# First PEER head: query projection, key scores and top-k choice split into two halves across the tensor, scalar and vector engines

A Trainium2 kernel in raw Bass, reviewed for correctness before it was run.

## The reference

~~~python
import math
import jax, jax.numpy as jnp
from jax import lax
import numpy as np
D_MODEL = 2048
BATCH = 1
SEQ = 256
DEPTH = 1
CHUNK = 64
SB_HEADS = 8
SB_HEAD_DIM = 128
SB_WIDTH = SB_HEADS * SB_HEAD_DIM
SB_QBLOCK = 128
HG_HEADS = 8
HG_KEY_DIM = 128
HG_VAL_DIM = 128
HG_WIDTH = HG_HEADS * HG_KEY_DIM
HG_VWIDTH = HG_HEADS * HG_VAL_DIM
RMS_EPS = 1e-6
PEER_HEADS = 8
PEER_HALF = 128
PEER_QDIM = 2 * PEER_HALF
N_KEYS = 128
N_EXPERTS = N_KEYS * N_KEYS
PEER_TOPK = 16
PEER_TOKBLOCK = 128
DEEPNORM_ALPHA = (2.0 * DEPTH) ** 0.25
DEEPNORM_BETA = (8.0 * DEPTH) ** -0.25
LN_EPS = 1e-5
IN_SIZES = (SB_WIDTH, SB_WIDTH, SB_WIDTH,
            HG_WIDTH, HG_WIDTH, HG_VWIDTH, HG_VWIDTH,
            D_MODEL, D_MODEL)
IN_OFFSETS = tuple(int(v) for v in np.cumsum(IN_SIZES)[:-1])
D_IN = int(sum(IN_SIZES))
kernel_name = "hybrid_sb_hgrn2_peer_deepnorm_block"
def layer_norm(x, g, b):
    xf = x.astype(jnp.float32)
    mu = jnp.mean(xf, axis=-1, keepdims=True)
    var = jnp.mean(jnp.square(xf - mu), axis=-1, keepdims=True)
    y = (xf - mu) * lax.rsqrt(var + LN_EPS) * g.astype(jnp.float32) + b.astype(jnp.float32)
    return y.astype(x.dtype)
def split_heads(t, n_heads):
    bsz, seq, _ = t.shape
    return t.reshape(bsz, seq, n_heads, -1).transpose(0, 2, 1, 3)
def merge_heads(t):
    bsz, nh, seq, d = t.shape
    return t.transpose(0, 2, 1, 3).reshape(bsz, seq, nh * d)
def stick_breaking_attention(q, k, v):
    seq = q.shape[2]
    scale = 1.0 / math.sqrt(q.shape[-1])
    outs = []
    for blk in range(seq // SB_QBLOCK):
        start = blk * SB_QBLOCK
        end = start + SB_QBLOCK
        z = jnp.einsum('bhqd,bhkd->bhqk', q[:, :, start:end], k[:, :, :end]) * scale
        t_pos = start + jnp.arange(SB_QBLOCK)
        s_pos = jnp.arange(end)
        mask = s_pos[None, :] < t_pos[:, None]
        log_1mb = jnp.where(mask, jax.nn.log_sigmoid(-z), 0.0)
        tail = lax.cumsum(log_1mb, axis=3, reverse=True) - log_1mb
        w = jnp.where(mask, jnp.exp(jax.nn.log_sigmoid(z) + tail), 0.0)
        outs.append(jnp.einsum('bhqk,bhkd->bhqd', w, v[:, :, :end]))
    return jnp.concatenate(outs, axis=2)
def hgrn2_chunk_scan(q, k, log_f, v):
    bsz, nh, seq, dk = q.shape
    dv = v.shape[-1]
    nc = seq // CHUNK
    def to_chunks(t):
        return t.reshape(bsz, nh, nc, CHUNK, t.shape[-1]).transpose(2, 0, 1, 3, 4)
    causal = jnp.tril(jnp.ones((CHUNK, CHUNK), dtype=bool))
    def step(state, inp):
        qc, kc, lfc, vc = inp
        b = jnp.cumsum(lfc, axis=2)
        diff = b[:, :, :, None, :] - b[:, :, None, :, :]
        decay = jnp.exp(jnp.where(causal[:, :, None], diff, -jnp.inf))
        scores = jnp.einsum('bhtd,bhsd,bhtsd->bhts', qc, kc, decay)
        o = (jnp.einsum('bhts,bhse->bhte', scores, vc)
             + jnp.einsum('bhtd,bhde->bhte', qc * jnp.exp(b), state))
        b_last = b[:, :, -1:, :]
        new_state = (jnp.exp(b_last[:, :, 0, :])[..., None] * state
                     + jnp.einsum('bhsd,bhse->bhde', kc * jnp.exp(b_last - b), vc))
        return new_state, o
    init = jnp.zeros((bsz, nh, dk, dv), jnp.float32)
    _, o = lax.scan(step, init, (to_chunks(q), to_chunks(k), to_chunks(log_f), to_chunks(v)))
    return o.transpose(1, 2, 0, 3, 4).reshape(bsz, nh, seq, dv)
def hybrid_mixer(h, w_in, lower_bound, hg_norm_g, w_branch_a, w_branch_b, w_out):
    f32 = jnp.float32
    proj = h @ w_in
    sb_q, sb_k, sb_v, hg_q, hg_f, hg_i, hg_g, gate_a, gate_b = jnp.split(proj, IN_OFFSETS, axis=-1)
    a_out = stick_breaking_attention(split_heads(sb_q, SB_HEADS).astype(f32),
                                     split_heads(sb_k, SB_HEADS).astype(f32),
                                     split_heads(sb_v, SB_HEADS).astype(f32))
    a_out = merge_heads(a_out).astype(h.dtype)
    lb = lower_bound.astype(f32).reshape(HG_HEADS, 1, HG_KEY_DIM)
    fgate = lb + (1.0 - lb) * jax.nn.sigmoid(split_heads(hg_f, HG_HEADS).astype(f32))
    o = hgrn2_chunk_scan(split_heads(hg_q, HG_HEADS).astype(f32), 1.0 - fgate, jnp.log(fgate),
                         split_heads(hg_i, HG_HEADS).astype(f32))
    o = o * lax.rsqrt(jnp.mean(jnp.square(o), axis=-1, keepdims=True) + RMS_EPS)
    b_out = (merge_heads(o) * hg_norm_g.astype(f32)
             * jax.nn.silu(hg_g.astype(f32))).astype(h.dtype)
    merged = jax.nn.sigmoid(gate_a) * (a_out @ w_branch_a) + jax.nn.sigmoid(gate_b) * (b_out @ w_branch_b)
    return merged @ w_out
def peer_ffn(h, w_q, sub_keys, u_tab, v_tab):
    bsz, seq, d = h.shape
    n_tok = bsz * seq
    hf = h.reshape(n_tok, d)
    q = (hf @ w_q).reshape(n_tok, PEER_HEADS, 2, PEER_HALF).astype(jnp.float32)
    half_scores = jnp.einsum('thpd,hpnd->thpn', q, sub_keys.astype(jnp.float32))
    s_top, i_top = lax.top_k(half_scores, PEER_TOPK)
    cand = (s_top[:, :, 0, :, None] + s_top[:, :, 1, None, :]).reshape(n_tok, PEER_HEADS, -1)
    cand_idx = (i_top[:, :, 0, :, None] * N_KEYS + i_top[:, :, 1, None, :]).reshape(n_tok, PEER_HEADS, -1)
    best, pos = lax.top_k(cand, PEER_TOPK)
    expert_idx = jnp.take_along_axis(cand_idx, pos, axis=-1)
    gates = jax.nn.softmax(best, axis=-1).astype(h.dtype)
    n_blk = n_tok // PEER_TOKBLOCK
    def block(args):
        xb, ib, gb = args
        act = jnp.einsum('td,thkd->thk', xb, u_tab[ib])
        w = gb * jax.nn.gelu(act, approximate=False)
        return jnp.einsum('thk,thkd->td', w, v_tab[ib])
    out = lax.map(block, (hf.reshape(n_blk, PEER_TOKBLOCK, d),
                          expert_idx.reshape(n_blk, PEER_TOKBLOCK, PEER_HEADS, PEER_TOPK),
                          gates.reshape(n_blk, PEER_TOKBLOCK, PEER_HEADS, PEER_TOPK)))
    return out.reshape(bsz, seq, d)
def setup_inputs(seed: int = 0) -> dict:
    key = jax.random.key(seed)
    ks = jax.random.split(key, 20)
    def nrm(k, shape, scale):
        return jax.random.normal(k, shape, jnp.float32) * scale
    L = DEPTH
    return {
        "x": nrm(ks[0], (BATCH, SEQ, D_MODEL), 1.0),
        "c": nrm(ks[1], (BATCH, D_MODEL), 1.0),
        "w_ada": nrm(ks[2], (L, D_MODEL, 6 * D_MODEL), 0.5 * D_MODEL ** -0.5),
        "b_ada": nrm(ks[3], (L, 6 * D_MODEL), 0.01),
        "w_in": nrm(ks[4], (L, D_MODEL, D_IN), D_MODEL ** -0.5),
        "hg_lb_logits": nrm(ks[5], (DEPTH + 1, HG_WIDTH), 0.1),
        "hg_norm_g": 1.0 + nrm(ks[6], (L, HG_VWIDTH), 0.02),
        "w_branch_a": nrm(ks[7], (L, SB_WIDTH, D_MODEL), SB_WIDTH ** -0.5),
        "w_branch_b": nrm(ks[8], (L, HG_VWIDTH, D_MODEL), HG_VWIDTH ** -0.5),
        "w_out": nrm(ks[9], (L, D_MODEL, D_MODEL), DEEPNORM_BETA * D_MODEL ** -0.5),
        "ln1_g": 1.0 + nrm(ks[10], (L, D_MODEL), 0.02),
        "ln1_b": nrm(ks[11], (L, D_MODEL), 0.02),
        "peer_wq": nrm(ks[12], (L, D_MODEL, PEER_HEADS * PEER_QDIM), D_MODEL ** -0.5),
        "peer_subkeys": nrm(ks[13], (L, PEER_HEADS, 2, N_KEYS, PEER_HALF), PEER_HALF ** -0.5),
        "peer_u": nrm(ks[14], (L, N_EXPERTS, D_MODEL), D_MODEL ** -0.5),
        "peer_v": nrm(ks[15], (L, N_EXPERTS, D_MODEL), DEEPNORM_BETA),
        "ln2_g": 1.0 + nrm(ks[16], (L, D_MODEL), 0.02),
        "ln2_b": nrm(ks[17], (L, D_MODEL), 0.02),
    }
def reference(x, c, w_ada, b_ada, w_in, hg_lb_logits, hg_norm_g, w_branch_a, w_branch_b, w_out,
              ln1_g, ln1_b, peer_wq, peer_subkeys, peer_u, peer_v, ln2_g, ln2_b):
    lower_bounds = jnp.cumsum(jax.nn.softmax(hg_lb_logits.astype(jnp.float32), axis=0), axis=0)
    cond = jax.nn.silu(c)
    for layer in range(DEPTH):
        mod = cond @ w_ada[layer] + b_ada[layer]
        shift1, scale1, gate1, shift2, scale2, gate2 = [m[:, None, :] for m in jnp.split(mod, 6, axis=-1)]
        h = x * (1.0 + scale1) + shift1
        y = hybrid_mixer(h, w_in[layer], lower_bounds[layer], hg_norm_g[layer],
                         w_branch_a[layer], w_branch_b[layer], w_out[layer])
        x = layer_norm(DEEPNORM_ALPHA * x + (1.0 + gate1) * y, ln1_g[layer], ln1_b[layer])
        h = x * (1.0 + scale2) + shift2
        y = peer_ffn(h, peer_wq[layer], peer_subkeys[layer], peer_u[layer], peer_v[layer])
        x = layer_norm(DEEPNORM_ALPHA * x + (1.0 + gate2) * y, ln2_g[layer], ln2_b[layer])
    return x
_drawn_inputs = setup_inputs
def setup_inputs(seed=0):
    import zlib
    import numpy as np
    out = dict(_drawn_inputs(seed))
    spreads = {}
    factors = {'hg_norm_g': 3.181, 'ln2_g': 2.899, 'ln2_b': 2.826}
    for name, (base, spread) in spreads.items():
        noise = np.random.default_rng([zlib.crc32(name.encode()), seed]).standard_normal(out[name].shape)
        drawn = base * np.exp(spread * noise) if base else spread * noise
        out[name] = __import__('jax').numpy.asarray(drawn.astype(out[name].dtype))
    for name, factor in factors.items():
        out[name] = (out[name] * factor).astype(out[name].dtype)
    return out
~~~

## The kernel before

This version passed the check below.

Parts that the change does not touch are left out, as marked.

~~~python
import itertools
import math
from contextlib import ExitStack, contextmanager
import numpy as np
import concourse.bass as bass
from concourse import mybir
F32 = mybir.dt.float32
U32 = mybir.dt.uint32
ALU = mybir.AluOpType
ACT = mybir.ActivationFunctionType
AX_X = mybir.AxisListType.X
ds = bass.ds
P = 128
TOKENS = 256
BLOCKS = TOKENS // P
D_MODEL = 2048
KT = D_MODEL // P
HEADS = 8
HEAD_DIM = 128
COLS = 256
PAIRS = HEADS * HEAD_DIM // COLS
CHUNK = KT * COLS
BRANCH_KT = HEADS * HEAD_DIM // P
LEVELS = 7
ADA_COLS = 4096
TOPK = 16
SLOTS = HEADS * TOPK
N_KEYS = 128
U_RING, V_RING = 5, 5
DENSE = 32
FIRST_DENSE = N_KEYS - DENSE
GATHERED = FIRST_DENSE * N_KEYS
BATCH = 512 // DENSE
BATCHES = TOKENS // BATCH
MASKS = 8
QUADS = 4
GROUP = P // QUADS
QCOLS = D_MODEL // QUADS
ALPHA = 2.0 ** 0.25
LN_EPS = 1e-5
RMS_EPS = 1e-6
Z_SCALE = 1.0 / math.sqrt(HEAD_DIM)
LOWEST = -3.0e38
EARLY_PAIRS = 3
EARLY_TILES = EARLY_PAIRS * 2 * COLS // P
EARLY_STEPS = KT // 2
MOD_COLS = 4 * P
V_BANKS, V_SLOTS, V_TURNS = (7, 2, 2, 2), (0, 1, 2, 2), (0, 0, 0, 1)
# ... lines 49 to 51 left out
GATES = D_MODEL // COLS
OUT0 = GATE0 + 3 * GATES
QUERY0 = OUT0 + D_MODEL // COLS
N_CHUNKS = QUERY0 + D_MODEL // COLS
C_IDENT = 0
C_ONES = C_IDENT + P
C_LATER = C_ONES + P
C_BEFORE = C_LATER + P
C_LEVELS = C_BEFORE + 3 * P
C_IOTA = C_LEVELS + 8 * P
C_SAME = C_IOTA + N_KEYS
C_MEAN = C_SAME + GROUP
C_END = C_MEAN + P
# ... lines 65 to 104 left out
def block_kernel(nc, consts, x_rows, x_t, cond_cols, ada_early, ada_late, bias_cols, bias_late, w_early, weights, lb_logits, norm_gain,
                 ln_rows, subkeys_t, expert_u, expert_v, dense_u, x_mid, out):
    with ExitStack() as ctx:
        def sb(name, shape, dt=F32):
            return ctx.enter_context(nc.sbuf_tensor(name, shape, dt))
        def sem(name):
            return ctx.enter_context(nc.semaphore(name))
# ... lines 112 to 179 left out
        WORK = 5088
# ... lines 181 to 201 left out
        at[0] = 0
        sk = part(2048).rearrange("p (c n) -> p c n", c=2 * HEADS)
        pq_t = [part(512) for _ in range(2)]
        out_term = pq_t[0].rearrange("p (b n) -> p b n", b=BLOCKS)
        rest = part(256).rearrange("p (c n) -> p c n", c=2)
        cand = part(256).rearrange("p (a c) -> p a c", a=TOPK)
# ... lines 208 to 216 left out
        expert = sb("expert", [P, BLOCKS, SLOTS], U32)
        late = pq_t[0][:, 0:256].rearrange("p (c n) -> p c n", c=2)
        act = [part(TOPK) for _ in range(2)]
        gel_q, wgt_q = part(TOPK), part(TOPK)
        gates_left = part(BLOCKS * SLOTS).rearrange("p (b s) -> p b s", b=BLOCKS)
        gates_q = part(BLOCKS * SLOTS).rearrange("p (b s) -> p b s", b=BLOCKS)
        col_t = part(TOKENS)
        distance = [pq_t[1][:, n * N_KEYS:(n + 1) * N_KEYS] for n in range(2)]
        raw_act = [pq_t[0][:, n * TOKENS:(n + 1) * TOKENS] for n in range(2)]
        products = [xr[:, 1], sk.rearrange("p c n -> p (c n)")]
        expert_q = sb("expert_q", [P, BLOCKS, SLOTS], U32)
        ps = ctx.enter_context(nc.psum_tensor("ps", [P, 8, 512], F32))
# ... lines 229 to 233 left out
        ada_used = [sem1(f"ada{s}_used") for s in range(2)]
        dve_step, act_step = sem("vector_steps"), sem("scalar_steps")
        early_loaded = [sem(f"early{s}_loaded") for s in range(2)]
        early_used = [sem1(f"early{s}_used") for s in range(2)]
        s_ones, s_first_mod = sem("ones_ready"), sem("first_products_summed")
        s_cleared, s_zero, s_sig, s_cond = sem("sums_cleared"), sem("mod_rows_cleared"), sem("cond_exp"), sem("cond_ready")
        s_mod, s_modc, s_h = sem("mod_products"), sem("mod_cols_ready"), sem("h_ready")
        s_q, s_k, s_v, s_z, s_log = sem("q_ready"), sem("k_ready"), sem("v_ready"), sem("scores"), sem("log_ready")
        s_pen, s_tail, s_u, s_wexp, s_w = sem("penalty"), sem("tails"), sem("w_log"), sem("w_exp"), sem("w_ready")
        s_pv, s_at = sem("attn_products"), sem1("attn_ready")
        s_ef, s_f, s_lf, s_d, s_x2 = sem("f_exp"), sem("f_ready"), sem("f_log_ready"), sem("decay_logs"), sem("decay_exp")
        s_hq, s_hv, s_eg, s_g, s_x3 = sem("hq_ready"), sem("hv_ready"), sem("g_exp"), sem1("g_ready"), sem("factors")
        s_lv, s_lvr, s_sc = sem("level_products"), sem("levels_read"), sem1("hgrn_scores")
        s_cr, s_crr, s_o, s_rs = sem("cross_products"), sem("cross_ready"), sem("o_products"), sem("rstd_ready")
        s_on, s_tr, s_bt = sem("o_normed"), sem("o_transposed"), sem1("hgrn_ready")
        s_ea, s_eb, s_a, s_am, s_bm = sem1("ga_exp"), sem1("gb_exp"), sem("branch_a"), sem1("a_merged"), sem1("b_merged")
        s_mm, s_row, s_mg = sem("mod_row_products"), sem1("mod_rows_ready"), sem1("merged_ready")
        s_xr, s_ln, s_sk = sem("x_rows_loaded"), [sem("ln1_loaded"), sem("ln2_loaded")], sem("subkeys_loaded")
        s_cen = sem("rows_read")
        s_x1, s_mid, s_xq = sem("x_mid_ready"), sem("x_mid_stored"), sem("x_quads_loaded")
        s_mean, s_avg, s_dev, s_spread = sem("quad_means"), sem("row_means"), sem("quad_variances"), sem("row_variances")
        s_y, s_var, s_std, s_xn, s_fin = sem1("out_added"), sem("ln_var"), sem("ln_rstd"), sem("x_normed"), sem("rows_final")
        s_h2, s_h2p, s_h2t = sem("h2_ready"), sem("h2_transposed"), sem("h2t_ready")
        s_pq, s_ks, s_kept = sem("pq_ready"), sem("key_scores"), sem("scores_kept")
        s_sd, s_se, s_ex, s_gt = sem("soft_in"), sem("soft_exp"), sem("experts_ready"), sem("gates_ready")
        s_exq, s_gq, s_gl = sem("experts_in_quads"), sem("gates_in_quads"), sem("gathered_gates_ready")
        dense_loaded = [sem(f"dense{s}_loaded") for s in range(2)]
        dense_used = [sem1(f"dense{s}_used") for s in range(2)]
        s_dact, s_tok, s_slot = sem("dense_act_ready"), sem("choice_transposed"), sem("choice_by_slot")
        s_col, s_colv, s_rowm, s_gmm, s_dw = sem("col_masks_act"), sem("col_masks_dve"), sem("row_masks"), sem("gate_products"), sem("dense_weights")
        s_dv, s_raw = sem("dense_v_added"), sem1("raw_act_used")
        u_loaded = [sem(f"u{s}_loaded") for s in range(U_RING)]
        u_used = [sem1(f"u{s}_used") for s in range(U_RING)]
        v_loaded = [sem(f"v{s}_loaded") for s in range(V_RING)]
        v_used = [sem1(f"v{s}_used") for s in range(V_RING)]
        s_gel, s_wgt, s_out = sem("gelu_ready"), sem("spread_weights_ready"), sem("out_stored")
        block = ctx.enter_context(nc.Block())
        halves = [slice(0, D_MODEL // 2), slice(D_MODEL // 2, D_MODEL)]
        def wait_alone(engine, sem, value):
            engine.wait_ge(sem, value)
            engine.nop(nofuse=True)
        def wait_for_row(engine, row):
            engine.wait_ge(u_used[row % U_RING], 2 + row // U_RING)
        F_ATTN = (4, 4, 4, 4)
        F_HGRN = tuple(n + m * 2 for n, m in zip(F_ATTN, (1, 1, 1, 0)))
        F_GATE = tuple(n + PAIRS for n in F_HGRN)
        F_OUT = tuple(n + m * GATES for n, m in zip(F_GATE, (1, 1, 1, 0)))
        F_QUERY = tuple(n + 2 for n in F_OUT)
        F_END = tuple(n + m * 4 for n, m in zip(F_QUERY, (1, 1, 0, 0)))
        FIRST_MASKS = 5
        FIRST_BESIDE = 8
# ... lines 285 to 289 left out
        def shares(steps, count):
            return {step: range(i * count // len(steps), (i + 1) * count // len(steps)) for i, step in enumerate(steps)}
        BEFORE_MASKS = 20
        DENSE_U_AT = shares(dense_steps[0], 4 * BEFORE_MASKS)
        for step, pieces in shares(dense_steps[1], 4 * (DENSE - BEFORE_MASKS)).items():
            DENSE_U_AT[step] = [4 * BEFORE_MASKS + i for i in pieces]
        DENSE_V_AT = shares(v_steps, 4 * DENSE)
        TOKENS_AT = shares(mask_steps, TOKENS)
        SOFT_AT = {choice_steps[4 * k - 2]: k for k in range(3, BLOCKS * HEADS)}
        BATCHES_OF_HEADS = [(0, 0, 1), (0, 1, 4), (0, 4, HEADS), (1, 0, HEADS)]
        QUADS_AT = {choice_steps[11]: ("experts", 1), choice_steps[14]: ("gates", 1), choice_steps[27]: ("experts", 2),
                    choice_steps[30]: ("gates", 2), (5, 1): ("experts", 3), (5, 2): ("gates", 3)}
        ACT_DELAY, MIX_DELAY = 2, 6
        GELU_AT, MIXED_AT, DONE_TOKENS = {}, {}, {}
# ... lines 304 to 308 left out
        WEIGH_AT, DONE_TILES = {}, {}
        for step in row_order[:row_order.index((HEADS, TOPK - 1)) + 1]:
            if step in mask_steps and mask_steps.index(step) >= MIX_DELAY and mask_steps.index(step) % 4 == MIX_DELAY % 4:
                WEIGH_AT[step] = mixed
                DONE_TILES[mixed] = done
# ... lines 314 to 318 left out
        DONE_TILES[mixed] = done
        assert done == DENSE and mixed == BATCHES - 1, (done, mixed)
        @block.sync
        def _(sp):
# ... lines 323 to 350 left out
            sp.wait_ge(s_mg, 1 + GATES)
            sp.dma_start(sk, subkeys_t).then_inc(s_sk, 16)
            stream(4, QUERY0, range(2), F_QUERY)
            for s in range(2):
# ... lines 355 to 358 left out
            for a in range(DENSE, 2 * DENSE):
                sp.wait_ge(dense_used[a % 2], 1 + a // 2)
                sp.dma_start(dense_slot[a % 2], expert_v[GATHERED + (a - DENSE) * P:GATHERED + (a - DENSE + 1) * P, :])\
                    .then_inc(dense_loaded[a % 2], 16)
            sp.wait_ge(s_mid, 16 * BLOCKS)
            for j in range(QUADS):
                sp.dma_start(xq[j * GROUP:(j + 1) * GROUP].rearrange("t b g c -> t (b g) c"),
                             x_mid.rearrange("(a t) (j c) -> j t a c", t=GROUP, j=QUADS)[j]).then_inc(s_xq, 16)
            sp.wait_ge(s_gmm, TOKENS)
            for j in range(QUADS):
                sp.dma_start(ln2q[j * GROUP:(j + 1) * GROUP], ln_rows[2:4, j * QCOLS:(j + 1) * QCOLS].partition_broadcast(GROUP))\
# ... lines 370 to 377 left out
        def _(pool):
# ... lines 379 to 394 left out
            pool.dma_start(ln1, ln_rows[0:2, :].partition_broadcast(P)).then_inc(s_ln[0], 16)
            def gather_row(table, indices, n, e, slots, row_used, row_loaded):
                row = n * TOPK + e
                ring = len(slots)
# ... lines 399 to 408 left out
            for b in range(BLOCKS):
                pool.wait_ge(s_x1, b + 1)
                pool.dma_start(x_mid[b * P:(b + 1) * P, :], xr[:, b]).then_inc(s_mid, 16)
            wait_alone(pool, s_ex, 1)
            for e in range(TOPK):
# ... lines 414 to 432 left out
        def _(act_e):
# ... lines 434 to 449 left out
            def q_copy(pair, bank):
                run(qk_t[:, pair, 0], ps[:, bank, :].rearrange("p (h t) -> p h t", h=2), ACT.Copy, scale=Z_SCALE).then_inc(s_q, 1)
            def v_copy(pair):
                act_e.wait_ge(used[V_SLOTS[pair]], 1 + F_ATTN[V_SLOTS[pair]] + V_TURNS[pair] + 1)
                run(v_rows, ps[:, V_BANKS[pair], :].rearrange("p (b n) -> p b n", b=2), ACT.Copy).then_inc(s_v, 1)
            act_e.wait_ge(s_first_mod, 1)
            for pair in (0, 2, 1):
                q_copy(pair, 2 * pair)
            v_copy(0)
            for pair in range(PAIRS):
# ... lines 460 to 465 left out
                act_e.wait_ge(s_pv, pair + 1)
                run(attn_t[:, 2 * pair:2 * pair + 2, :], ps[:, 7, :].rearrange("p (h t) -> p h t", h=2), ACT.Copy).then_inc(s_at, 1)
                if pair == EARLY_PAIRS - 1:
                    act_e.wait_ge(used[0], 1 + F_ATTN[0] + 2)
# ... lines 470 to 472 left out
            with me.loop(PAIRS, 5) as i:
# ... lines 474 to 478 left out
                act_e.wait_ge(used[1], i + (1 + F_HGRN[1] + 1))
                run(hq_t, ps[:, 1, :], ACT.Copy).then_inc(s_hq, 1)
                act_e.wait_ge(s_d, i + 1)
                run(decay[:, 0:4], decay[:, 0:4], ACT.Exp).then_inc(s_x2, 1)
                run(decay[:, 4:8], decay[:, 4:8], ACT.Exp).then_inc(s_x2, 1)
                act_e.wait_ge(used[2], i + (1 + F_HGRN[2] + 1))
                run(hv_rows, ps[:, 2, :].rearrange("p (b n) -> p b n", b=2), ACT.Copy).then_inc(s_hv, 1)
                act_e.wait_ge(s_cr, i + 1)
                run(cross_t, ps[:, 2, 0:256].rearrange("p (h t) -> p h t", h=2), ACT.Copy).then_inc(s_crr, 1)
                act_e.wait_ge(s_o, i + 1)
                for m in range(4):
# ... lines 490 to 503 left out
            for n in range(12):
                act_e.wait_ge(s_mm, n + 1)
                run(mod_rows[:, n * 512:(n + 1) * 512], ps[:, 5 + n % 2, :], ACT.Copy).then_inc(s_row, 1)
            act_e.wait_ge(s_mm, 13)
            run(gate2q, ps[:, 5, :], ACT.Identity, bias=1.0).then_inc(s_row, 1)
# ... lines 509 to 529 left out
            def gelu(n):
# ... lines 531 to 533 left out
                to_quads(lambda k, g: gel_q[k * GROUP:(k + 1) * GROUP, g * QUADS:(g + 1) * QUADS],
                         lambda k, g: act[n % 2][g * GROUP:(g + 1) * GROUP, k * QUADS:(k + 1) * QUADS], ACT.Gelu).then_inc(s_gel, 1)
            def to_quads(target, source, function):
                for k in range(QUADS):
                    for g in range(QUADS):
                        last = run(target(k, g), source(k, g), function)
                        if k * QUADS + g < QUADS * QUADS - 1:
                            me.step(last)
                return last
            def batch_to_quads(target, source, i):
                b, first, end = BATCHES_OF_HEADS[i]
                grouped = target[:, b, :].rearrange("p (h g q) -> p h g q", h=HEADS, g=QUADS)
                by_slot = source[:, b, :].rearrange("p (h k q) -> p h k q", h=HEADS, k=QUADS)
                return to_quads(lambda k, g: grouped[k * GROUP:(k + 1) * GROUP, first:end, g, :],
                                lambda k, g: by_slot[g * GROUP:(g + 1) * GROUP, first:end, k, :], ACT.Copy)
            def experts_to_quads(i):
                b, _, end = BATCHES_OF_HEADS[i]
# ... lines 551 to 560 left out
            def dense_gelu(a):
                done = DONE_TOKENS[a]
                act_e.wait_ge(dense_used[a % 2], 2 + a // 2)
                if a == 16:
                    act_e.wait_ge(s_ex, HEADS)
                    wait_for_row(act_e, 3 * TOPK - 1)
                if done < TOKENS:
                    last = run(dense_act[a // 16][:, a % 16, done:TOKENS], ps[:, 4 + a % 2, done:TOKENS], ACT.Gelu)
                if done:
                    if done < TOKENS:
                        me.step(last)
                    earlier = sum(DONE_TOKENS[x] > 0 for x in range(a - 1))
                    act_e.wait_ge(s_raw, 1 + earlier)
                    last = run(raw_act[a % 2][:, 0:done], ps[:, 4 + a % 2, 0:done], ACT.Gelu)
                last.then_inc(s_dact, 1)
            def choice_by_slot(b):
                t = slice(b * P, (b + 1) * P)
                act_e.wait_ge(s_tok, b + 1)
                run(row_t[:, t], ps[:, 6, 0:P], ACT.Copy)
                run(col_t[:, t], ps[:, 6, P:2 * P], ACT.Copy)
                run(minus_col_t[:, t], ps[:, 6, P:2 * P], ACT.Copy, scale=-1.0)
                run(gate_t[:, t], ps[:, 6, 2 * P:3 * P], ACT.Copy)
                run(minus_gate_t[:, t], ps[:, 6, 2 * P:3 * P], ACT.Copy, scale=-1.0).then_inc(s_slot, 1)
            def mask_cols(t):
                if t >= MASKS:
                    act_e.wait_ge(s_gmm, t - MASKS + 1)
                act_e.wait_ge(s_slot, t // P + 1)
                me.link(run(distance[t // 2 % 2], keys, ACT.Abs, bias=minus_col_t[:, t:t + 1]))
                run(col_mask[:, t % MASKS], distance[t // 2 % 2], ACT.Relu, bias=gate_t[:, t:t + 1], scale=minus_gate_t[:, t:t + 1])\
                    .then_inc(s_col, 1)
            for h in range(HEADS):
                s = h % 2
                act_e.wait_ge(used[s], 1 + F_QUERY[s] + h // 2 + 1)
                run(pq_t[s], ps[:, 6 + s, :], ACT.Copy).then_inc(s_pq, 1)
                act_e.wait_ge(s_ks, h + 1)
                if h == 0:
                    act_e.wait_ge(s_mid, 16 * BLOCKS)
                for b in range(BLOCKS):
                    last = run(kept_scores[b][:, 2 * h:2 * h + 2, :],
                               ps[:, 4 + b, s * 2 * N_KEYS:(s + 1) * 2 * N_KEYS].rearrange("p (c n) -> p c n", c=2), ACT.Copy)
                last.then_inc(s_kept, 1)
                if h == 0:
                    soft_exp(0)
                if h == 1:
                    experts_to_quads(0)
                if h == 4:
                    soft_exp(1)
                    gates_to_quads(0)
                    gelu(0)
                if h == 6:
                    soft_exp(2)
            for n in range(1, BLOCKS * HEADS):
                for e in range(TOPK):
                    if (n, e) in SOFT_AT:
                        nc.scalar.preload_act_table_set("natural_log_exp_and_others")
                        soft_exp(SOFT_AT[n, e])
                        nc.scalar.preload_act_table_set("gelu_and_others")
                    if (n, e) in QUADS_AT:
                        of, i = QUADS_AT[n, e]
                        (experts_to_quads if of == "experts" else gates_to_quads)(i)
                    if n == FIRST_MASKS and e == 0:
                        for b in range(BLOCKS):
                            choice_by_slot(b)
                    for a in GELU_AT.get((n, e), ()):
                        dense_gelu(a)
                    for t in TOKENS_AT.get((n, e), ()):
                        if t % 2 == 0:
                            mask_cols(t)
                    if n == BLOCKS * HEADS - 1 and e == 6:
                        nc.scalar.preload_act_table_set("natural_log_exp_and_others")
                        rstd_of_groups(0, 0, QUADS)
# ... lines 632 to 636 left out
        LEVEL_BANKS = (3, 5, 0, 3)
        @block.tensor
        def _(pe):
            mm = nc.tensor.matmul
            def project_t(bank, slot, rhs, tiles=KT, first=0, halves=range(2)):
                for c in halves:
                    for k in range(tiles):
                        last = mm(ps[:, bank, c * TOKENS:(c + 1) * TOKENS], ring[slot][:, first + k, c * P:(c + 1) * P],
                                  rhs[:, k, :], start=(k == 0), stop=(k == tiles - 1))
                return last
            def project_rows(bank, slot, lhs, blocks=range(BLOCKS)):
                for b in blocks:
                    for k in range(KT):
                        last = mm(ps[:, bank, b * COLS:(b + 1) * COLS], lhs[:, k, b * P:(b + 1) * P],
                                  ring[slot][:, k, :], start=(k == 0), stop=(k == KT - 1))
                return last
            pe.wait_ge(s_ones, 1)
            for g in range(EARLY_STEPS):
                pe.wait_ge(used[(2 * g + 1) % 4], 2 + (2 * g + 1) // 4)
                for j in range(4):
                    last = mm(ps[:, 6 + g % 2, j:j + 1], mod_sum[g % 2][:, j * P:(j + 1) * P], one_col, start=True, stop=True)
                last.then_inc(s_mod, 1)
                pe.wait_ge(early_loaded[g % 2], (g // 2 + 1) * 16)
                for k in range(2):
                    pe.wait_ge(s_h, 2 * g + k + 1)
                    for c in range(EARLY_TILES):
                        first, end = g == 0 and k == 0, g == EARLY_STEPS - 1 and k == 1
                        last = mm(ps[:, c // 2, c % 2 * TOKENS:(c % 2 + 1) * TOKENS], early_slot[g % 2][:, k, c * P:(c + 1) * P],
                                  h_t[:, 2 * g + k, :], start=first and c % 2 == 0, stop=end, skip_group_check=True)
# ... lines 666 to 712 left out
            tails(2)
            project_t(0, 0, h_t, halves=[1]).then_inc(used[0], 1)
            attend(2)
            pe.wait_ge(loaded[1], (F_ATTN[1] + 2) * 16)
# ... lines 717 to 727 left out
            with pe.Fori(0, PAIRS) as i:
# ... lines 729 to 761 left out
                last.then_inc(s_o, 1)
                project_t(7, 3, h_t, halves=[1]).then_inc(used[3], 1)
                pe.wait_ge(s_on, i + 1)
                for m in range(4):
# ... lines 766 to 780 left out
            def spread_mod_rows(which):
                for n in which:
                    if n > 1:
                        pe.wait_ge(s_row, n)
                    if n == 12:
# ... lines 786 to 789 left out
                        continue
                    mm(ps[:, 5 + n % 2, :], ones, mod_rows[:, n * 512:(n + 1) * 512], start=True, stop=True).then_inc(s_mm, 1)
            for s in range(2):
                pe.wait_ge(ada_used[s], 1 + KT)
# ... lines 794 to 813 left out
            def weigh_row(n, e):
# ... lines 815 to 817 left out
                for j in range(QUADS):
                    last = mm(ps[j * GROUP:(j + 1) * GROUP, n // HEADS * QUADS + g, :], spread_w[n % 2][:, e, :],
                              v_slot[row % V_RING][:, j * QCOLS:(j + 1) * QCOLS],
                              start=n % HEADS == 0 and e % QUADS == 0, stop=False, skip_group_check=True)
                last.then_inc(v_used[row % V_RING], 1)
            def mean_of_quads(turn, groups, column, source, ready, done):
                pe.wait_ge(ready, turn + 1)
                for a in groups:
                    last = mm(ps[:, a, column:column + 1], mean_quads, source[:, a:a + 1], start=True, stop=True, skip_group_check=True)
                last.then_inc(done, 1)
            def means(turn, groups):
# ... lines 829 to 831 left out
            def dense_u_piece(i):
# ... lines 833 to 838 left out
                for k in range(4 * q, 4 * q + 4):
                    last = mm(ps[:, 4 + a % 2, 0:TOKENS], tile[:, k, :], h2_t[:, k, :], start=k == 0, stop=k == KT - 1)
                if q == 3:
                    last.then_inc(dense_used[a % 2], 1)
            def dense_v_piece(i):
# ... lines 844 to 847 left out
                for r in range(2 * q, 2 * q + 2):
                    for j in range(QUADS):
                        last = mm(ps[j * GROUP:(j + 1) * GROUP, r, :], dense_act[a // 16][:, a % 16, r * GROUP:(r + 1) * GROUP],
                                  dense_slot[t % 2][:, j * QCOLS:(j + 1) * QCOLS], start=False, stop=False, skip_group_check=True)
                if i == 4 * DENSE - 1:
                    last.then_inc(s_dv, 1)
                elif q == 3:
                    last.then_inc(dense_used[t % 2], 1)
            def transpose_choice(b):
                if b:
                    pe.wait_ge(s_slot, b)
                for c in range(2):
                    nc.tensor.transpose(ps[:, 6, c * P:(c + 1) * P], halves_of[:, c, b, :], ident)
                nc.tensor.transpose(ps[:, 6, 2 * P:3 * P], gates[:, b, :], ident).then_inc(s_tok, 1)
            def spread_gates(t):
                i = t // BATCH
                if t % BATCH == 0:
                    pe.wait_ge(s_rowm, i + 1)
                    if i > 1:
                        pe.wait_ge(s_dw, i - 1)
                if t % 2 == 0:
                    pe.wait_ge(s_col, t // 2 + 1)
                else:
                    pe.wait_ge(s_colv, t // 2 + 1)
                mm(ps[:, 6 + i % 2, t % BATCH * DENSE:(t % BATCH + 1) * DENSE], col_mask[:, t % MASKS], row_mask[i % 2][:, t % BATCH, :],
                   start=True, stop=True, skip_group_check=True).then_inc(s_gmm, 1)
            for h in range(HEADS):
                s = h % 2
                pe.wait_ge(loaded[s], (F_QUERY[s] + h // 2 + 1) * 16)
                for i in range(4):
                    for k in range(8 * (i % 2), 8 * (i % 2) + 8):
                        last = mm(ps[:, 6 + s, i // 2 * TOKENS:(i // 2 + 1) * TOKENS], ring[s][:, k, i // 2 * P:(i // 2 + 1) * P],
                                  h2_t[:, k, :], start=k == 0, stop=k == KT - 1)
                    if i == 3:
                        last.then_inc(used[s], 1)
                    if h == HEADS - 2 and i == 0:
                        pe.wait_ge(s_wgt, 1)
                    if h >= HEADS - 2:
                        weigh_row(0, 4 * (h - HEADS + 2) + i)
                pe.wait_ge(s_pq, h + 1)
                if h > 1:
                    pe.wait_ge(s_kept, h - 1)
                for b in range(BLOCKS):
                    for c in range(2):
                        last = mm(ps[:, 4 + b, (2 * s + c) * N_KEYS:(2 * s + c + 1) * N_KEYS],
                                  pq_t[s][:, c * TOKENS + b * P:c * TOKENS + (b + 1) * P], sk[:, 2 * h + c, :], start=True, stop=True)
                last.then_inc(s_ks, 1)
            pe.wait_ge(s_kept, HEADS)
            for n in range(1, BLOCKS * HEADS + 1):
                pe.wait_ge(s_wgt, n)
                if n == FIRST_MASKS:
                    pe.wait_ge(s_gt, BLOCKS * HEADS)
                    for b in range(BLOCKS):
                        transpose_choice(b)
                    pe.wait_ge(s_slot, BLOCKS)
                if n == HEADS + 1:
                    pe.wait_ge(s_dw, BATCHES)
                for e in range(FIRST_BESIDE if n == 1 else 0, TOPK):
                    weigh_row(n - 1, e)
                    for i in DENSE_U_AT.get((n, e), ()):
                        dense_u_piece(i)
                    for t in TOKENS_AT.get((n, e), ()):
                        spread_gates(t)
                    for i in DENSE_V_AT.get((n, e), ()):
                        dense_v_piece(i)
                    if n == BLOCKS * HEADS - 2 and e == 13:
                        means(0, range(QUADS))
                    if n == BLOCKS * HEADS - 1 and e == 4:
                        variances(0, range(QUADS))
                    if n == BLOCKS * HEADS and e >= QUADS and e % QUADS == 1:
                        means(e // QUADS, [QUADS + e // QUADS - 1])
                    if n == BLOCKS * HEADS and e >= QUADS and e % QUADS == 3:
                        variances(e // QUADS, [QUADS + e // QUADS - 1])
            means(QUADS, [BLOCKS * QUADS - 1])
            variances(QUADS, [BLOCKS * QUADS - 1])
        @block.vector
        def _(dve):
# ... lines 925 to 942 left out
            for g in range(EARLY_STEPS):
# ... lines 944 to 946 left out
                for a in range(2):
# ... lines 948 to 951 left out
                    for r in range(KT // 2):
                        factor = cond[:, a * KT // 2 + r:a * KT // 2 + r + 1]
                        if a == 0 and r == 0:
                            row = v.tensor_scalar(total, tile[:, r], factor, None, ALU.mult)
                        else:
# ... lines 957 to 1089 left out
            for i in range(2):
                for s in range(4):
                    dve.wait_ge(used[s], i + (1 + F_OUT[s] + 1))
                    dve.wait_ge(s_y, i * 4 + (1 + s))
                    c = slice((i * 4 + s) * COLS, (i * 4 + s + 1) * COLS)
                    for b in range(BLOCKS):
                        last = v.scalar_tensor_tensor(out=y[:, b], in0=gate1[:, c], scalar=1.0, in1=ps[:, s, b * COLS:(b + 1) * COLS],
# ... lines 1097 to 1126 left out
                dve.wait_ge(s_xn, b + 1)
                me.link(v.tensor_tensor(xr[:, b], xr[:, b], ln1[:, 0], ALU.mult))
                v.tensor_tensor(xr[:, b], xr[:, b], ln1[:, 1], ALU.add).then_inc(s_x1, 1)
            def spread(a, n):
                return a.unsqueeze(2).to_broadcast([P, n, TOPK])
            def best8(values, source):
                for value, scores in zip(values, source):
                    me.step(v.max(value[:, 0:8], scores))
                wait_alone(dve, *me.reached())
            def strike(values, indices, source, reduced):
                for j in range(len(source)):
                    me.step(v.max_index(indices[j][:, 0:8], values[j][:, 0:8], source[j]))
                    me.step(v.match_replace(reduced[j], values[j][:, 0:8], source[j], LOWEST))
                wait_alone(dve, *me.reached())
            def next8(values, indices, reduced):
                for value, left in zip(values, reduced):
                    me.step(v.max(value[:, 8:16], left))
                wait_alone(dve, *me.reached())
                for j in range(len(reduced)):
                    me.step(v.max_index(indices[j][:, 8:16], values[j][:, 8:16], reduced[j]))
                me.settle()
            def choice(k):
                b, h = k // HEADS, k % HEADS
                own = slice(h * TOPK, (h + 1) * TOPK)
                wait_alone(dve, s_kept, h + 1)
                values, indices = [top_v[:, c] for c in range(2)], [top_i[:, c] for c in range(2)]
                source, left = [kept_scores[b][:, 2 * h + c, :] for c in range(2)], [rest[:, c] for c in range(2)]
                best8(values, source)
                strike(values, indices, source, left)
                next8(values, indices, left)
                yield
                me.step(v.tensor_copy(top_if, top_i[:]))
                me.step(v.tensor_tensor(cand, spread(top_v[:, 0], TOPK), top_v[:, 1].unsqueeze(1).to_broadcast([P, TOPK, TOPK]), ALU.add))
                wait_alone(dve, *me.reached())
                pairs, pairs_left = [cand.rearrange("p a c -> p (a c)")], [onehot[:, 0:256]]
                best8([best], pairs)
                strike([best], [pos[:]], pairs, pairs_left)
                yield
                next8([best], [pos[:]], pairs_left)
                v.tensor_scalar(gates[:, b, own], best, best[:, 0:1], None, ALU.subtract).then_inc(s_sd, 1)
                me.step(v.tensor_scalar(hilo[:, 0], pos[:], 4, None, ALU.logical_shift_right))
                me.link(v.tensor_scalar(hilo[:, 1], pos[:], 15, None, ALU.bitwise_and))
                me.link(v.tensor_copy(hilo_f, hilo[:].rearrange("p c k -> p (c k)")))
                me.link(v.tensor_tensor(onehot.rearrange("p (k a) -> p k a", a=TOPK), spread(hilo_f, 2 * TOPK),
                                        iota.unsqueeze(1).to_broadcast([P, 2 * TOPK, TOPK]), ALU.is_equal))
                yield
                for c in range(2):
                    half = onehot[:, c * 256:(c + 1) * 256].rearrange("p (k a) -> p k a", a=TOPK)
                    me.step(v.tensor_tensor(half, half, top_if[:, c].unsqueeze(1).to_broadcast([P, TOPK, TOPK]), ALU.mult))
                me.settle()
                me.link(v.tensor_reduce(halves_of[:, :, b, own], onehot.rearrange("p (c k a) -> p c k a", c=2, a=TOPK), AX_X, ALU.add))
                me.link(v.scalar_tensor_tensor(out=expert_f[:, 0:TOPK], in0=halves_of[:, 0, b, own], scalar=float(N_KEYS),
                                               in1=halves_of[:, 1, b, own], op0=ALU.mult, op1=ALU.add))
                v.tensor_copy(expert[:, b, own], expert_f[:, 0:TOPK]).then_inc(s_ex, 1)
            def normed_gates(k):
                b, h = k // HEADS, k % HEADS
                own = slice(h * TOPK, (h + 1) * TOPK)
                dve.wait_ge(s_se, k + 1)
                me.link(v.tensor_reduce(soft_sum, gates[:, b, own], AX_X, ALU.add))
# ... lines 1186 to 1190 left out
            def reduce_row(n, e):
                row = n * TOPK + e
                s = row % U_RING
                if n == 3 and e == 0:
                    dve.wait_ge(s_kept, HEADS)
                if row:
                    dve.wait_ge(u_used[(row - 1) % U_RING], 2 + (row - 1) // U_RING)
# ... lines 1198 to 1200 left out
            def weigh(n):
                b, h = n // HEADS, n % HEADS
                dve.wait_ge(s_gel, n + 1)
                dve.wait_ge(s_gq, 1 + next(i for i, (c, first, end) in enumerate(BATCHES_OF_HEADS) if c == b and first <= h < end))
                me.link(v.tensor_tensor(wgt_q, gel_q, gates_q[:, b, h * TOPK:(h + 1) * TOPK], ALU.mult))
                if n > 1:
# ... lines 1207 to 1293 left out
            for _ in range(4):
                next(picks)
            dve.wait_ge(s_mid, 16 * BLOCKS)
            block0 = block0_rows()
            for n in range(BLOCKS * HEADS):
# ... lines 1299 to 1330 left out
def kernel(x, c, w_ada, b_ada, w_in, hg_lb_logits, hg_norm_g, w_branch_a, w_branch_b, w_out,
# ... lines 1332 to 1373 left out
    args = [nc.dram_tensor(n, a.shape, F32, kind="ExternalInput").ap() for n, a in arrays.items()]
    out = nc.dram_tensor("out", (TOKENS, D_MODEL), F32, kind="ExternalOutput").ap()
    x_mid = nc.dram_tensor("x_mid", (TOKENS, D_MODEL), F32, kind="Internal").ap()
# ... lines 1377 to 1380 left out
~~~

## The change

The change shortens the path from the second-stage activations to the first expert gathers. For head 0, the scalar engine copies the first half of the query out of PSUM while the tensor engine projects the second half. The first sub-key scores then run between two pieces of that projection, and the vector engine starts its top-16 search on them before the second scores exist. Four new semaphores carry the half-steps; heads 1 to 7 keep the old order.

~~~diff
--- before.py
+++ after.py
@@ -254,8 +254,9 @@
         s_mean, s_avg, s_dev, s_spread = sem("quad_means"), sem("row_means"), sem("quad_variances"), sem("row_variances")
         s_y, s_var, s_std, s_xn, s_fin = sem1("out_added"), sem("ln_var"), sem("ln_rstd"), sem("x_normed"), sem("rows_final")
         s_h2, s_h2p, s_h2t = sem("h2_ready"), sem("h2_transposed"), sem("h2t_ready")
         s_pq, s_ks, s_kept = sem("pq_ready"), sem("key_scores"), sem("scores_kept")
+        s_half, s_pq_half, s_ks_half, s_first = sem("query_half"), sem("pq_half_ready"), sem("key_scores_half"), sem("first_scores_kept")
         s_sd, s_se, s_ex, s_gt = sem("soft_in"), sem("soft_exp"), sem("experts_ready"), sem("gates_ready")
         s_exq, s_gq, s_gl = sem("experts_in_quads"), sem("gates_in_quads"), sem("gathered_gates_ready")
         dense_loaded = [sem(f"dense{s}_loaded") for s in range(2)]
         dense_used = [sem1(f"dense{s}_used") for s in range(2)]
@@ -587,19 +588,35 @@
                 act_e.wait_ge(s_slot, t // P + 1)
                 me.link(run(distance[t // 2 % 2], keys, ACT.Abs, bias=minus_col_t[:, t:t + 1]))
                 run(col_mask[:, t % MASKS], distance[t // 2 % 2], ACT.Relu, bias=gate_t[:, t:t + 1], scale=minus_gate_t[:, t:t + 1])\
                     .then_inc(s_col, 1)
+            def keep(h, b, halves):
+                s = h % 2
+                return run(kept_scores[b][:, 2 * h + halves.start:2 * h + halves.stop, :],
+                           ps[:, 4 + b, (2 * s + halves.start) * N_KEYS:(2 * s + halves.stop) * N_KEYS].rearrange("p (c n) -> p c n", n=N_KEYS),
+                           ACT.Copy)
+            def first_scores():
+                act_e.wait_ge(s_half, 1)
+                run(pq_t[0][:, 0:TOKENS], ps[:, 6, 0:TOKENS], ACT.Copy).then_inc(s_pq_half, 1)
+                act_e.wait_ge(s_ks_half, 1)
+                act_e.wait_ge(s_mid, 16 * BLOCKS)
+                me.step(keep(0, 1, slice(0, 1)))
+                keep(0, 0, slice(0, 1)).then_inc(s_first, 1)
+                act_e.wait_ge(used[0], 1 + F_QUERY[0] + 1)
+                run(pq_t[0][:, TOKENS:2 * TOKENS], ps[:, 6, TOKENS:2 * TOKENS], ACT.Copy).then_inc(s_pq, 1)
+                act_e.wait_ge(s_ks, 1)
+                keep(0, 0, slice(1, 2)).then_inc(s_first, 1)
+                keep(0, 1, slice(1, 2)).then_inc(s_kept, 1)
+            first_scores()
             for h in range(HEADS):
                 s = h % 2
-                act_e.wait_ge(used[s], 1 + F_QUERY[s] + h // 2 + 1)
-                run(pq_t[s], ps[:, 6 + s, :], ACT.Copy).then_inc(s_pq, 1)
-                act_e.wait_ge(s_ks, h + 1)
-                if h == 0:
-                    act_e.wait_ge(s_mid, 16 * BLOCKS)
-                for b in range(BLOCKS):
-                    last = run(kept_scores[b][:, 2 * h:2 * h + 2, :],
-                               ps[:, 4 + b, s * 2 * N_KEYS:(s + 1) * 2 * N_KEYS].rearrange("p (c n) -> p c n", c=2), ACT.Copy)
-                last.then_inc(s_kept, 1)
+                if h:
+                    act_e.wait_ge(used[s], 1 + F_QUERY[s] + h // 2 + 1)
+                    run(pq_t[s], ps[:, 6 + s, :], ACT.Copy).then_inc(s_pq, 1)
+                    act_e.wait_ge(s_ks, h + 1)
+                    for b in range(BLOCKS):
+                        last = keep(h, b, slice(0, 2))
+                    last.then_inc(s_kept, 1)
                 if h == 0:
                     soft_exp(0)
                 if h == 1:
                     experts_to_quads(0)
@@ -870,8 +887,14 @@
                 else:
                     pe.wait_ge(s_colv, t // 2 + 1)
                 mm(ps[:, 6 + i % 2, t % BATCH * DENSE:(t % BATCH + 1) * DENSE], col_mask[:, t % MASKS], row_mask[i % 2][:, t % BATCH, :],
                    start=True, stop=True, skip_group_check=True).then_inc(s_gmm, 1)
+            def score_half(h, c):
+                s = h % 2
+                for b in range(BLOCKS):
+                    last = mm(ps[:, 4 + b, (2 * s + c) * N_KEYS:(2 * s + c + 1) * N_KEYS],
+                              pq_t[s][:, c * TOKENS + b * P:c * TOKENS + (b + 1) * P], sk[:, 2 * h + c, :], start=True, stop=True)
+                return last
             for h in range(HEADS):
                 s = h % 2
                 pe.wait_ge(loaded[s], (F_QUERY[s] + h // 2 + 1) * 16)
                 for i in range(4):
@@ -879,19 +902,22 @@
                         last = mm(ps[:, 6 + s, i // 2 * TOKENS:(i // 2 + 1) * TOKENS], ring[s][:, k, i // 2 * P:(i // 2 + 1) * P],
                                   h2_t[:, k, :], start=k == 0, stop=k == KT - 1)
                     if i == 3:
                         last.then_inc(used[s], 1)
+                    if h == 0 and i == 1:
+                        last.then_inc(s_half, 1)
+                    if h == 0 and i == 2:
+                        pe.wait_ge(s_pq_half, 1)
+                        score_half(h, 0).then_inc(s_ks_half, 1)
                     if h == HEADS - 2 and i == 0:
                         pe.wait_ge(s_wgt, 1)
                     if h >= HEADS - 2:
                         weigh_row(0, 4 * (h - HEADS + 2) + i)
                 pe.wait_ge(s_pq, h + 1)
                 if h > 1:
                     pe.wait_ge(s_kept, h - 1)
-                for b in range(BLOCKS):
-                    for c in range(2):
-                        last = mm(ps[:, 4 + b, (2 * s + c) * N_KEYS:(2 * s + c + 1) * N_KEYS],
-                                  pq_t[s][:, c * TOKENS + b * P:c * TOKENS + (b + 1) * P], sk[:, 2 * h + c, :], start=True, stop=True)
+                for c in range(1 if h == 0 else 0, 2):
+                    last = score_half(h, c)
                 last.then_inc(s_ks, 1)
             pe.wait_ge(s_kept, HEADS)
             for n in range(1, BLOCKS * HEADS + 1):
                 pe.wait_ge(s_wgt, n)
@@ -1147,14 +1173,15 @@
                 me.settle()
             def choice(k):
                 b, h = k // HEADS, k % HEADS
                 own = slice(h * TOPK, (h + 1) * TOPK)
-                wait_alone(dve, s_kept, h + 1)
                 values, indices = [top_v[:, c] for c in range(2)], [top_i[:, c] for c in range(2)]
                 source, left = [kept_scores[b][:, 2 * h + c, :] for c in range(2)], [rest[:, c] for c in range(2)]
-                best8(values, source)
-                strike(values, indices, source, left)
-                next8(values, indices, left)
+                for own_halves in ((slice(0, 1), slice(1, 2)) if k == 0 else (slice(0, 2),)):
+                    wait_alone(dve, *((s_first, own_halves.stop) if k == 0 else (s_kept, h + 1)))
+                    best8(values[own_halves], source[own_halves])
+                    strike(values[own_halves], indices[own_halves], source[own_halves], left[own_halves])
+                    next8(values[own_halves], indices[own_halves], left[own_halves])
                 yield
                 me.step(v.tensor_copy(top_if, top_i[:]))
                 me.step(v.tensor_tensor(cand, spread(top_v[:, 0], TOPK), top_v[:, 1].unsqueeze(1).to_broadcast([P, TOPK, TOPK]), ALU.add))
                 wait_alone(dve, *me.reached())
~~~

## The check

The check is the build for the chip, then a run in the instruction-level simulator with its race detector on. The run must end, and the outputs must be finite and agree with the reference within bounds. The ways it can end:

A. it passes
B. a data race: two accesses to the same memory (SBUF, PSUM or DRAM) that nothing orders, a PSUM bank conflict among them
C. a semaphore race: a wait that different increments can meet, or an increment or clear that is not ordered with a wait and can change what the wait sees
D. deadlock or hang: instructions wait on each other for ever, whether the build finds the cycle, the simulator stops, or the run times out
E. NaN or inf turns up in an output or on the way
F. wrong values: finite, but they differ from the reference by more than the check allows
G. a read of memory that was never written or still holds another tile's data, or an access out of bounds
H. the build refuses the kernel: no space, an operand or instruction that the hardware rules do not allow, or a check of the builder such as low-precision accumulation
I. the chip stops the program with an error

## The review, before the run

**PSUM bank 6 (least trust).** Head 0 projects into `ps[:, 6 + s, i // 2 * TOKENS:(i // 2 + 1) * TOKENS]` with `s = 0`. Pieces i=0 and i=1 fill columns 0:256, and pieces i=2 and i=3 fill columns 256:512. A bank is 512 fp32, so both halves lie in bank 6, on all 128 partitions.

After i=1 the tensor engine does `last.then_inc(s_half, 1)` and goes straight into the eight matmuls of i=2. Its next wait, `pe.wait_ge(s_pq_half, 1)`, comes only after those eight are issued. Meanwhile the scalar engine passes `act_e.wait_ge(s_half, 1)` and runs `run(pq_t[0][:, 0:TOKENS], ps[:, 6, 0:TOKENS], ACT.Copy)`.

So a ScalarE read of bank 6 and TensorE writes to bank 6 have no order between them, and the overlap is the purpose of the edit. The columns are disjoint, but the Trainium skill's PSUM page says two engines in one bank and quadrant collide even at disjoint columns. The first matmul of i=2 also has `start=True`, which acts on the written-bits of the whole bank.

The old code had no such pair: the copy waited for `used[s]`, after i=3, and the next head went to bank 7. The visible code elsewhere alternates banks in the same way: `4 + a % 2`, `6 + i % 2`, `5 + n % 2`.

**PSUM banks 4 and 5.** `score_half(0, 0)` writes columns 0:128, and `keep(0, ·, slice(0, 1))` reads them after `s_ks_half`. `score_half(0, 1)` writes columns 128:256 only after `pe.wait_ge(s_pq, h + 1)`. The scalar engine raises `s_pq` after both keeps in its own order, so these accesses are ordered. For later heads, the copy that raises `s_pq` likewise follows the previous head's keeps. Safe.

**Accumulation in bank 6.** The first half is closed by `stop` at k=15 before the second opens. The scores inserted between i=2 and i=3 go to other banks. Written-bit clearing leaves data alone, so values stay right.

**pq_t[0].** The half-0 scores read columns 0:256 after `s_pq_half`. The second copy writes columns 256:512 after `used[0]`. Head 2 overwrites the buffer after the scalar engine has waited for `s_ks` 1, so both score halves have read it. Safe.

**kept_scores.** `act_e.wait_ge(s_mid, 16 * BLOCKS)` still precedes the first write. The vector engine reads block 0 half 0 after `s_first` 1 and half 1 after `s_first` 2, each raised by the keep that wrote it. Block 1 is read from k=8 after `s_kept` 1; both of its keeps precede or carry that increment. Safe.

**Counts.** `s_half`, `s_pq_half` and `s_ks_half` each go to 1 and are waited for at 1. `s_first` goes to 2 with waits at 1 and 2. `s_pq`, `s_ks` and `s_kept` still gain one per head, 8 in all. `used[0]` is still raised once per head that uses it. In the head loop each semaphore has one producing engine. Safe.

**Deadlock.** The chain is i=1, copy, half scores, keeps (`s_mid` comes from the Pool DMA, which does not depend on head 0), then i=3, `used[0]`, second copy, second scores. The tensor engine waits only for `s_pq_half` before i=3, and the scalar engine raises that before it needs `s_mid` or `used[0]`. No cycle.

**Vector engine.** The lists are sliced consistently. `next8` ends in `me.settle()`, and `top_v`, `top_i` and `rest` are indexed by half. Starting earlier touches only those buffers, and `s_first` already implies `s_mid`. The waits for `sk` and `h2_t` are not in the head loop, which is shown whole, so they precede it and still cover the earlier scores.

**Shapes and numerics.** `keep` uses `n=N_KEYS`, giving [128, 1, 128] or [128, 2, 128] on both sides. The arithmetic is unchanged. Four more semaphores on roughly 140 is under the 256 on the core, of which some are reserved.

The open question is only whether the detector judges PSUM by bank or by byte. The unordered pair in bank 6 is real either way.

Chances: A 0.20, B 0.71, C 0.02, D 0.02, E 0.005, F 0.015, G 0.01, H 0.015, I 0.005.

Forecast: B

## The result

The version failed with a data race.

~~~text
PsumBankConflict: PSUM bank conflict (core 0): Activation READ(ps) and the earlier PE WRITE(ps) both use PSUM bank 6, partitions 0-31, and nothing orders them: the earlier instruction is PE instruction #2248 and engine Activation is only synchronized with PE instructions through #2240. Two engines may not access one 2048-byte PSUM bank within the same 32-partition quadrant at the same time, reads included and whether or not their bytes overlap (here partitions 0-127 on PE and 0-127 on Activation): the bank is one single-ported RAM per partition and the hardware does not arbitrate. On trn2 the NEFF runs to completion and NRT reports TRAINIUM_NC_ERROR_TYPE_PSUM_COLLISION (NRT_EXEC_COMPLETED_WITH_ERR, code 1004), a colliding read can return corrupted data and a colliding Activation or DVE write is mostly dropped; measured for every pairing of a PE write, an Activation read or write and a DVE read or write in one block, clean across quadrants and across banks. Order the two with a semaphore wait, or put them on different banks. (neuron-cc's scheduler fences such pairs, in a pass concourse does not run; Tile serializes the accesses to each PSUM bank.)
Prior Instruction I-5983 :  PE Matmult out=[dt.float32@ps_set+3328:[[4096, 128], [1, 256]]] in=[dt.float32@arena_set+26368:[[28672, 128], [1, 256]], dt.float32@arena_set+1920:[[28672, 128], [1, 128]]] start_tensor_calc=False stop_tensor_calc=False tile_size=(128, 128) tile_position=(0, 0) 
Current Instruction I-3474 : ACT Activation wait:S[query_half]>=1 out=[dt.float32@work_set+2048:[[5088, 128], [1, 256]]] in=[dt.float32@ps_set+3072:[[4096, 128], [1, 256]], 0, 1, 0] func=ActivationFunctionType.Copy  update:S[pq_half_ready]++1
~~~

## The repair

A later version passed the same check. Against the failing version:

~~~diff
--- before.py
+++ after.py
@@ -596,19 +596,19 @@
                            ACT.Copy)
             def first_scores():
                 act_e.wait_ge(s_half, 1)
                 run(pq_t[0][:, 0:TOKENS], ps[:, 6, 0:TOKENS], ACT.Copy).then_inc(s_pq_half, 1)
                 act_e.wait_ge(s_ks_half, 1)
                 act_e.wait_ge(s_mid, 16 * BLOCKS)
                 me.step(keep(0, 1, slice(0, 1)))
                 keep(0, 0, slice(0, 1)).then_inc(s_first, 1)
                 act_e.wait_ge(used[0], 1 + F_QUERY[0] + 1)
-                run(pq_t[0][:, TOKENS:2 * TOKENS], ps[:, 6, TOKENS:2 * TOKENS], ACT.Copy).then_inc(s_pq, 1)
+                run(pq_t[0][:, TOKENS:2 * TOKENS], ps[:, 7, TOKENS:2 * TOKENS], ACT.Copy).then_inc(s_pq, 1)
                 act_e.wait_ge(s_ks, 1)
                 keep(0, 0, slice(1, 2)).then_inc(s_first, 1)
                 keep(0, 1, slice(1, 2)).then_inc(s_kept, 1)
             first_scores()
             for h in range(HEADS):
                 s = h % 2
                 if h:
                     act_e.wait_ge(used[s], 1 + F_QUERY[s] + h // 2 + 1)
                     run(pq_t[s], ps[:, 6 + s, :], ACT.Copy).then_inc(s_pq, 1)
@@ -893,19 +893,19 @@
                 for b in range(BLOCKS):
                     last = mm(ps[:, 4 + b, (2 * s + c) * N_KEYS:(2 * s + c + 1) * N_KEYS],
                               pq_t[s][:, c * TOKENS + b * P:c * TOKENS + (b + 1) * P], sk[:, 2 * h + c, :], start=True, stop=True)
                 return last
             for h in range(HEADS):
                 s = h % 2
                 pe.wait_ge(loaded[s], (F_QUERY[s] + h // 2 + 1) * 16)
                 for i in range(4):
                     for k in range(8 * (i % 2), 8 * (i % 2) + 8):
-                        last = mm(ps[:, 6 + s, i // 2 * TOKENS:(i // 2 + 1) * TOKENS], ring[s][:, k, i // 2 * P:(i // 2 + 1) * P],
+                        last = mm(ps[:, 6 + max(s, i // 2 if h == 0 else 0), i // 2 * TOKENS:(i // 2 + 1) * TOKENS], ring[s][:, k, i // 2 * P:(i // 2 + 1) * P],
                                   h2_t[:, k, :], start=k == 0, stop=k == KT - 1)
                     if i == 3:
                         last.then_inc(used[s], 1)
                     if h == 0 and i == 1:
                         last.then_inc(s_half, 1)
                     if h == 0 and i == 2:
                         pe.wait_ge(s_pq_half, 1)
                         score_half(h, 0).then_inc(s_ks_half, 1)
                     if h == HEADS - 2 and i == 0:
~~~

## Which parts matter

Each of these was run through the same check:

- only the part of the repair at lines 605 to 605 (from `run(pq_t[0][:, TOKENS:2 * TOKENS], ps[:, 6, TOKENS:2 * TOKENS], ACT.Co`) of the failing version: failed with a data race, as before
- only the part of the repair at lines 902 to 902 (from `last = mm(ps[:, 6 + s, i // 2 * TOKENS:(i // 2 + 1) * TOKENS], ring[s]`) of the failing version: gave wrong values ("output 0 (1, 256, 2048): relative error 1.347e-01 (under 2e-2 is asked for); farthest at (0, 162, 1693): 9.979835510253906 for 5.812402725219727")

## Why

The fault is in head 0 of the query loop.

The tensor engine projects the first half of the query with i=0 and i=1 and the second half with i=2 and i=3. All four pieces write `ps[:, 6 + s, i // 2 * TOKENS:(i // 2 + 1) * TOKENS]` with `s = 0`. The halves are therefore columns 0:256 and 256:512 of the same PSUM bank 6, on all 128 partitions.

**Order of events.**
- The last matmul of i=1 raises `s_half`.
- The tensor engine goes straight on to the eight matmuls of i=2, which write columns 256:512. Its next wait, `pe.wait_ge(s_pq_half, 1)`, stands after them.
- The scalar engine passes `act_e.wait_ge(s_half, 1)` and runs `run(pq_t[0][:, 0:TOKENS], ps[:, 6, 0:TOKENS], ACT.Copy)`. That wait covers PE work only up to the end of i=1.

So the copy and the eight i=2 matmuls use one bank and all of its quadrants with nothing between them. The matmuls of i=3 are not part of the race, because they follow the wait on `s_pq_half`.

**The message, by arithmetic.**
- The copy reads `ps_set+3072`, which is 6 × 512, the start of bank 6. It carries the wait on `query_half`.
- The matmul writes `ps_set+3328`, which is 3072 + 256, the second half of that bank.
- The copy is ordered with PE through #2240, and the conflict is with #2248, eight later. If #2240 is the matmul that raises `s_half`, then #2248 is k=7, the last of i=2.
- The operand `arena_set+1920` agrees: 7 × 256 + 128 = 1920 is `ring[0][:, 7, 128:256]`, if slot 0 starts at offset 0. The allocation is in lines left out.
- Both flags print False, as they must for k=7.

The bytes do not overlap. The conflict is over the bank.

**The repair.** The tensor-engine line becomes `6 + max(s, i // 2 if h == 0 else 0)`. For head 0 the second half goes to bank 7, while later heads keep `6 + s`. The first copy now reads bank 6 while i=2 writes bank 7, so the overlap stays and the conflict is gone.

The scalar-engine line, `ps[:, 7, TOKENS:2 * TOKENS]`, makes the second copy read the bank where that half now lies.

The runs of the parts separate the two:
- With the scalar line alone, the race came back as before, because the matmuls still write bank 6 beside the first copy.
- With the tensor line alone, the check ended in wrong values, relative error 1.347e-01. The race was gone, but the second copy read columns 256:512 of bank 6, which head 0 no longer writes. Whatever was left there entered the scores of the second sub-key half.

The first line removes the race and the second keeps the values right; both are needed. This is a cure, since the two engines no longer touch one bank at that point.

Bank 7 is also free for head 1. Its projection starts after `pe.wait_ge(s_pq, h + 1)` at h=0, and `s_pq` is raised by the copy that reads bank 7.

The rest of the change can stay, the early `s_half` included once the banks differ: `keep`, `score_half`, the sliced `choice` and the four semaphores are untouched by the repair and passed with it.

Waiting for `s_pq_half` before i=2 would also order the pair, at the price of the overlap (not run).

## On a chip

Yes, harm is to be expected: the Trainium skill's page on PSUM reports that a TensorE write and a ScalarE read in one bank and quadrant raise `PSUM_COLLISION` (status 1004) even at disjoint columns, and that the colliding read mostly returns wrong data. Here that could corrupt the first half of head 0's query and so its expert choice, whenever the copy and the i=2 matmuls really overlap, which the code sets them up to do. This version was not run on a chip.

## The review in hindsight

The review named the fault, the two instructions and the right letter.

The deciding step was to turn the index `6 + s, i // 2 * TOKENS` into a bank number for both halves. It then asked where the tensor engine next waits after raising `s_half`: "Its next wait, `pe.wait_ge(s_pq_half, 1)`, comes only after those eight are issued." That count of eight fits the gap between #2240 and #2248 in the message.

It also kept values apart from ordering. It said that clearing written-bits leaves the data alone, so it expected a conflict and not wrong numbers.

Its remarks on banks 4 and 5, on `pq_t[0]`, on the counts and on deadlock hold: the repaired version leaves those lines as they are, save for the bank that the second copy reads, and passes.

One small flaw is the closing doubt whether PSUM is judged "by bank or by byte". The page it cites had already settled that for the hardware, and the check's own wording for a data race counts a PSUM bank conflict. The 0.20 left for a pass was more than that evidence allowed.

## What to carry to other kernels

When a change lets one engine read the first part of a PSUM result while TensorE still produces the second, convert both column ranges to bank numbers. Disjoint columns of one 2 KiB bank in the same 32-partition quadrant still conflict, reads included. A semaphore on the last matmul of the first part orders only the work up to it, so look for the producer's next wait from which the read's completion follows (the reader's own increment, or one that a later compute instruction of its engine raises), and list every matmul issued before it. If the second part moves to another bank, check what else uses that bank and move the part's reader too: here the write moved alone removed the race but gave wrong values.
